# A change to a kernel

A Trainium2 kernel in raw Bass. Each change is traced through the code before it is run; then its result is given, and at the end why.

## The inputs

From the reference program:

~~~python
D_MODEL = 1024
BATCH = 1
SEQ = 512
DEPTH = 1
HEAD_DIM = 64
ATTN_WIDTH = D_MODEL // 2
N_ATTN_HEADS = ATTN_WIDTH // HEAD_DIM
N_KV_HEADS = 2
KV_WIDTH = N_KV_HEADS * HEAD_DIM
WINDOW = 128
BLOCK = 128
ROPE_THETA = 500000.0
ROTARY_DIM = HEAD_DIM // 4
POOL_WINDOWS = (2, 4, 8, 16)
N_POOL_GROUPS = len(POOL_WINDOWS)
POOL_WIDTH = D_MODEL // 2
POOL_GROUP_WIDTH = POOL_WIDTH // N_POOL_GROUPS
MIX_WIDTH = ATTN_WIDTH + POOL_WIDTH
IN_WIDTH = ATTN_WIDTH + 2 * KV_WIDTH + POOL_WIDTH
D_FF = 2816
EPS = 1e-6
DEPTH_2 = 2
CHUNK = 64
ROPE_THETA_2 = 10000.0
A_Q_HEADS = (D_MODEL // 2) // HEAD_DIM
A_KV_HEADS = A_Q_HEADS // 4
A_WINDOW = 128
A_PREV_CHUNKS = A_WINDOW // CHUNK
B_KEY_DIM = 128
B_VAL_DIM = 128
B_HEADS = (D_MODEL // 2) // B_VAL_DIM
B_BLOCK = 32
C_HEADS = D_MODEL // HEAD_DIM
C_PREV_CHUNKS = 8
REL_CLIP = 128
CONV_WIDTH = 3
A_Q_DIM = A_Q_HEADS * HEAD_DIM
A_KV_DIM = A_KV_HEADS * HEAD_DIM
B_QK_DIM = B_HEADS * B_KEY_DIM
B_V_DIM = B_HEADS * B_VAL_DIM
def setup_inputs(seed=0):
    out = dict(first_inputs(seed))
    for name, value in second_inputs(seed + 1).items():
        if name != "x":
            out[name + "_2"] = value
    return out
def setup_inputs(seed=0):
    import zlib
    import numpy as np
    out = dict(_drawn_inputs(seed))
    spreads = {}
    factors = {'sink_logits': 64.0, 'even_sinks_2': 64.0, 'hgrn_norm_w_2': 7.749, 'ffn_conv_b_2': 3.335}
    for name, (base, spread) in spreads.items():
        noise = np.random.default_rng([zlib.crc32(name.encode()), seed]).standard_normal(out[name].shape)
        drawn = base * np.exp(spread * noise) if base else spread * noise
        out[name] = jnp.asarray(drawn.astype(out[name].dtype))
    for name, factor in factors.items():
        out[name] = (out[name] * factor).astype(out[name].dtype)
    return out
~~~

## The kernel

This version passes the check below. Parts that the changes do not touch are left out, as marked.

~~~python
import concourse.bass as bass
import numpy as np
from concourse import mybir
from contextlib import ExitStack
F32 = mybir.dt.float32
F32R = mybir.dt.float32r
U32 = mybir.dt.uint32
U16 = mybir.dt.uint16
ALU = mybir.AluOpType
ACT = mybir.ActivationFunctionType
P = 128
T = 512
D = 1024
KD = D // P
F = 2816
KF = F // P
# ... lines 17 to 21 left out
HALF = T // 2
# ... lines 23 to 31 left out
SEVEN = ("up1", "up2", "up3", "up4")
PLAIN = 6
QUAD = KD // 2 * P
# ... lines 35 to 48 left out
    def __init__(self, name, kind, pairs, groups, evac, first=0, lead=0):
        self.name, self.kind, self.pairs, self.groups, self.evac = name, kind, pairs, groups, evac
# ... lines 51 to 69 left out
    _s.q0, _s.g0, _s.p0 = _q, _g, _p
# ... lines 71 to 76 left out
BY = {s.name: s for s in STAGES}
# ... lines 78 to 117 left out
def repeat(eng, n, body, first=0, last=0):
# ... lines 119 to 130 left out
def build(nc, x_t, vecs, weights, mixer_consts, pool_tab, small_consts, pool_w, sinks, rel_bias, out_t, scratch, skew, stop=None):
# ... lines 132 to 134 left out
    with ExitStack() as ctx:
        base = nc.sbuf_base
        place = [(base + 31) // 32 * 32]
        ROOM = T * 4
        def at(name, shape, dt, offset):
            return nc.alloc_sbuf_tensor_at(name, shape, dt, offset=offset)
# ... lines 141 to 144 left out
        def sem(name):
            return ctx.enter_context(nc.semaphore(name))
        act_at = place[0]
# ... lines 148 to 158 left out
        prod = new("prod", T)
# ... lines 160 to 173 left out
        proj = at("proj", [P, 24 * T], F32, act_at)
        mconst = at("mconst", [P, 2 * T + 384], F32, act_at + 24 * ROOM)
        swapped = at("swapped", [P, T], F32, act_at + 27 * ROOM)
# ... lines 177 to 180 left out
        squares = at("squares", [P, KD * T], F32, act_at)
        squares0 = at("squares0", [P, KD * T], F32, act_at + 32 * ROOM)
        squares1 = at("squares1", [P, KD * T], F32, act_at + 16 * ROOM)
# ... lines 184 to 189 stand in the diff
        xq32 = at("xq32", [P, 14 * XQ], F32, act_at + 32 * ROOM)
        open_hi = at("open_hi", [P, PAIR], F32R, x_at + 8 * ROOM)
        open_lo = at("open_lo", [P, PAIR], F32R, x_at + 12 * ROOM)
        y = at("y", [P, KD * T], F32, x_at)
        up_at = lambda n, words, k: at(n, [P, words], F32, act_at + k * ROOM)
        pool_at = act_at + 14 * ROOM
        pw = at("pw", [P, 4 * P], F32, pool_at)
        ptab = at("ptab", [P, 4 * TAIL], F32, pool_at + ROOM)
        csum = at("csum", [P, T + 1 + 2 * PAD], F32, pool_at + 6 * ROOM)
        pool_e = at("pool_e", [P, T + 1], F32, pool_at + 8 * ROOM)
# ... lines 200 to 209 left out
        s_t, reset, o_norm, o_sq = sq, gated, gate, prod
# ... lines 211 to 215 left out
        mask3 = at("mask3", [P, P], F32, spare_at)
        weigh_words, turned_words = weigh[:, :].bitcast(U16), turned[:, :].bitcast(U16)
        halves = at("halves", [P, 8 * T], U16, halves_at)
        crossed = [at(f"crossed{k}", [P, 4 * T], U16, o) for k, o in enumerate((sq_at, act_at + 26 * ROOM))]
# ... lines 220 to 223 left out
        raw_landed = [sem(f"raw_landed{k}") for k in range(2)]
# ... lines 225 to 257 left out
        ssum_ready = sem("ssum_ready")
# ... lines 259 to 334 left out
        hg_gated = sem("hg_gated")
        xq_sum, xq_hi_ready, xq_ready = sem("xq_sum"), sem("xq_hi_ready"), sem("xq_ready")
        seven_done = sem("seven_done")
        seven_kept = sem("seven_kept")
# ... lines 339 to 345 stand in the diff
        h_sum, h_std, h_inv = tiny[:, 232:236], tiny[:, 236:240], tiny[:, 244:248]
        lb_m, lb_e, lb_s, lb, lb_rest = (tiny[:, 192 + 8 * k:200 + 8 * k] for k in range(5))
        IN, OUT = ("in1", "in2"), ("out1", "out2")
        def key_bias(n, lo, nk):
            off = (lo - (n - 1)) * P
            return mask[:, off:off + nk * P]
        def pool_gpsimd(eng):
            for g, w in enumerate(POOL_WINDOWS):
# ... lines 354 to 358 left out
                eng.tensor_tensor(pool_e[:, :], csum[:, PAD + half:PAD + half + T + 1], csum[:, PAD - half:PAD - half + T + 1],
                                  ALU.subtract).then_inc(csum_used, 1)
# ... lines 361 to 365 left out
                eng.tensor_tensor(own, gated[:, :], own, ALU.subtract).then_inc(pool_diff, 1)
# ... lines 367 to 446 left out
        def pair_load_act(eng, step):
# ... lines 448 to 452 left out
            eng.dma_start(raw[:, q % 2 * PAIR:(q % 2 + 1) * PAIR], weights[st.name][q - st.q0]).then_inc(raw_landed[q % 2], 16)
        def slot_act(eng, i):
# ... lines 455 to 466 left out
            if s == 0 and 0 <= c < KD:
                eng.wait_ge(w_weighed, NPARTS * (c + 1))
                eng.activation(chunk(mix_hi, c), pair_bank(c), ACT.Copy).then_inc(w_mix_hi, 1)
# ... lines 470 to 477 left out
        def slot_dve(eng, i, link, between=lambda: None):
# ... lines 479 to 515 left out
            if s == 0 and 0 <= c < KD:
                eng.wait_ge(w_mix_hi, c + 1)
                eng.tensor_tensor(chunk(mix_lo, c), pair_bank(c), chunk(mix_hi, c).bitcast(F32), ALU.subtract).then_inc(w_mix, 1)
# ... lines 519 to 627 left out
        def grouped_act(eng, a, i):
            u0 = a * GSTEPS[0]
            u = i - 2
            if 0 <= u < GSTEPS[a]:
# ... lines 632 to 636 left out
                eng.activation(g_turned_at(a, u)[:, :, 0:w], both[:, :, 0:w], ACT.Copy).then_inc(g_copied, 1)
            c = mixed_at(a, i)
            if c is not None:
                eng.wait_ge(g_weighed, u0 + len(GPARTS[a]) * (c + 1))
                eng.activation(chunk(mix_hi, c), pair_bank(c), ACT.Copy).then_inc(mix_hi_ready, 1)
# ... lines 642 to 649 left out
        def grouped_dve(eng, a, i, link):
# ... lines 651 to 675 left out
            if c is not None:
                eng.wait_ge(mix_hi_ready, KD * a + 4 + c + 1)
                eng.tensor_tensor(chunk(mix_lo, c), pair_bank(c), chunk(mix_hi, c).bitcast(F32), ALU.subtract).then_inc(mix_ready, 1)
# ... lines 679 to 694 left out
        def rope_dve(eng, a, j):
# ... lines 696 to 701 left out
            eng.tensor_tensor(prod[:, :], swapped[:, :], sin, ALU.mult).then_inc(g_rope_read, 1)
            eng.wait_ge(g_rope_read, r + 1)
            eng.wait_ge(rope_cos, r + 1)
            eng.tensor_tensor(tile_at(a, j), up[:, :], prod[:, :], ALU.add).then_inc(g_rope_done, 1)
# ... lines 706 to 775 left out
        def hgrn_act(eng, g):
# ... lines 777 to 797 left out
            if 0 <= hd < 4 and e == 7:
                eng.wait_ge(hg_tp, 2 * hd + 1)
                eng.activation(chunk(hf, hd), bank(O_BANK), ACT.Copy).then_inc(hg_tb, 1)
            if 0 <= hd < 4 and e == 13:
                eng.wait_ge(hg_tp, 2 * hd + 2)
                eng.activation(chunk(hv, hd), bank(O_BANK), ACT.Copy).then_inc(hg_ta, 1)
# ... lines 804 to 814 left out
            if 0 <= hd < 4 and e == 15:
                eng.wait_ge(hg_gated, hd + 1)
                eng.activation(chunk(mix_hi, 4 + hd), chunk(hg, hd), ACT.Copy).then_inc(mix_hi_ready, 1)
        def hgrn_begin_dve(eng, link):
# ... lines 819 to 822 left out
            eng.tensor_tensor(lb_m[:, 4:8], lb1, lb_s[:, 0:4], ALU.subtract).then_inc(lb_ready, 1)
# ... lines 824 to 827 left out
        def hgrn_dve(eng, g, link):
# ... lines 829 to 849 left out
            if g == 57:
                eng.wait_ge(hg_cum, 1)
                cum = hc[:, :].rearrange("p (b l) -> p b l", l=HGRN_BLOCK)
                eng.tensor_tensor(hf.rearrange("p (b l) -> p b l", l=HGRN_BLOCK),
                                  cum[:, :, HGRN_BLOCK - 1:HGRN_BLOCK].to_broadcast([P, 4 * NHB, HGRN_BLOCK]), cum,
                                  ALU.subtract).then_inc(hg_diff, 1)
# ... lines 856 to 927 left out
        def tail_product(m, hf):
            return (gate, gated, prod, up)[m % 4] if hf else (gate, gated, prod)[m % 3]
# ... lines 930 to 961 left out
        def quad(t, n, count=1):
            return t[:, n * QUAD:(n + count) * QUAD]
# ... lines 964 to 966 left out
            return slice((7 + n) * XQ, (7 + n + count) * XQ)
        def seven_index(st, f):
            return SEVEN.index(st.name) * (KF - PLAIN) + f - PLAIN
# ... lines 970 to 975 stand in the diff
        def first_piece(t, j):
            w = KD * P // X_LOADS
            return t[:, 0:PAIR].rearrange("p (a k) -> p a k", a=2)[:, :, j * w:(j + 1) * w]
        @block.sync
        def _(sp):
            for st in stages:
                src = weights[st.name]
                def load(i, s, st=st, src=src):
# ... lines 984 to 986 left out
                    if st.kind == "in":
                        n = PAIR
                        a = src[i * 2 + s] if isinstance(i, int) else src[bass.ds(i * 2 + s, 1)].rearrange("a p w -> (a p) w")
                    else:
# ... lines 991 to 993 left out
                        a = src[m] if isinstance(i, int) else src[bass.ds(m, 1)].rearrange("a p w -> (a p) w")
                        a = a[:, c0:c0 + n]
                    if st.q0 == 0 and s == 0 and isinstance(i, int) and i == 0:
                        w = KD * T // X_LOADS
                        for j in range(X_LOADS):
                            done = raw_landed[0] if j == X_LOADS - 1 else first_landed[j]
# ... lines 1000 to 1006 left out
                    sp.dma_start(raw[:, slot * PAIR:slot * PAIR + n], a).then_inc(raw_landed[slot], 16)
# ... lines 1008 to 1054 left out
        def _(pe):
# ... lines 1056 to 1060 left out
            def mean_squares(r):
                pe.wait_ge(small_landed, 16)
                pe.wait_ge(ssum_ready, KD * (r + 1))
# ... lines 1064 to 1076 left out
            def mean_half(hf, st):
                apart = 2 if hf and st.name in OUTS_HALVED else 1
                if hf:
                    pe.wait_ge(ssum_ready, KD * (st.stat + 1) - apart)
                    pe.wait_ge(sq_ready, KD * (st.stat + 1))
                else:
                    if st.name in DOWNS:
                        pe.wait_ge(ssum_ready, KD * st.stat + KD - 1)
# ... lines 1085 to 1087 left out
                for b in (2 * hf, 2 * hf + 1):
                    own = bank(STATS_BANK)[:, b:b + 1]
                    ins = pe.matmul(own, ssum[:, b * P:(b + 1) * P], mean_d[:, 0:1], start=True, stop=False)
                    if b % 2:
                        ins.then_inc(ssum_ready if hf else a_sum, apart)
# ... lines 1093 to 1179 left out
            def first_pair_pe(st):
                before = stages[stages.index(st) - 1]
# ... lines 1182 to 1184 left out
                for hf in range(2):
                    for k in range(KD):
                        if hf == 0 and k == 0 and not gated_pair:
                            pe.wait_ge(lo_rounded, q + 1)
                            pe.wait_ge(evacuated, st.g0 - 1)
                            pe.wait_ge(a_evac, halves_up_to(before))
# ... lines 1191 to 1220 left out
            def values_pe(st):
                before = BY["down3"]
                n0, q = HALVED.index(before.name), st.q0
                for hf in range(2):
                    for kk in range(4):
                        if hf == 0 and kk == 0:
                            pe.wait_ge(lo_rounded, q + 1)
                            pe.wait_ge(evacuated, st.g0 - 1)
                            pe.wait_ge(a_evac, halves_up_to(before))
# ... lines 1230 to 1315 left out
            def seven_pe(st, f):
                n, q = seven_index(st, f), st.q0 + f
                ra, rb, rc = seven_banks(st, f)
# ... lines 1319 to 1342 left out
                pe.wait_ge(w_sum_lo_ready, 3 * n + 1)
                quarter(ra, of_sum(0), 4, False).then_inc(seven_done, 1)
                quarter(rb, of_pair(8), 1, True).then_inc(seven_done, 1)
                pe.wait_ge(seven_kept, 3 * n + 2)
                pe.wait_ge(w_sum_lo_ready, 3 * n + 2)
                quarter(ra, of_sum(1), 5, False).then_inc(seven_done, 1)
                pe.wait_ge(seven_kept, 3 * n + 3)
                pe.wait_ge(w_sum_lo_ready, 3 * n + 3)
                quarter(rb, of_sum(2), 3, False).then_inc(seven_done, 1)
# ... lines 1352 to 1393 left out
            def weave_out_pe(pe, st, a):
                for g in range(1, KD * KD // (2 if a else 1) + 1):
# ... lines 1396 to 1408 left out
                    elif end:
# ... lines 1410 to 1413 left out
            for st in stages:
# ... lines 1415 to 1421 left out
                    split_pe(pe, st)
                elif st.name in OUT:
                    weave_out_pe(pe, st, OUT.index(st.name))
                elif st.kind == "in":
# ... lines 1426 to 1432 stand in the diff
                            slot = (st.q0 + s) % 2
                            opens = isinstance(i, int) and i == 0 and s == 0 and not mixed
                            if opens and halves:
# ... lines 1436 to 1445 left out
                            elif i:
                                pe.wait_ge(evacuated, st.g0)
                            for k in range(KD):
# ... lines 1449 to 1470 left out
                                if s == 1 and isinstance(i, int) and i == 0 and not mixed:
                                    if k == stats_at:
# ... lines 1473 to 1507 left out
        def round_weights(eng, q, i, per):
            slot = q % 2
            wait(eng, raw_landed[slot], 16 * (q // 2 + 1) + 8 * per * i)
# ... lines 1511 to 1513 left out
            eng.activation(w_hi[:, w], raw[:, w], ACT.Copy).then_inc(hi_rounded, 1)
        def round_piece(eng, piece):
            if piece:
                q, p = piece
                if p == 0:
                    eng.wait_ge(raw_landed[q % 2], 16 * (q // 2 + 1))
                    eng.wait_ge(pair_done, q - 1)
                w = piece_of(q, p)
                eng.activation(w_hi[:, w], raw[:, w], ACT.Copy).then_inc(hi_piece, 1)
# ... lines 1523 to 1530 left out
        def rest_weights(eng, q, i, per):
            slot = q % 2
            wait(eng, hi_rounded, whole_rounds(q) + per * i)
            n = PAIR_TILES[q] * P
            w = slice(slot * PAIR, slot * PAIR + n)
            eng.tensor_tensor(w_lo[:, w], raw[:, w], w_hi[:, w].bitcast(F32), ALU.subtract).then_inc(lo_rounded, 1)
        def square(eng, r, m, src, parity):
            wait_act(eng, ssum_ready, KD * r + m - 1)
            eng.activation(chunk(sq, parity), src, ACT.Square).then_inc(sq_ready, 1)
        def add_square(eng, r, m, parity):
            wait(eng, sq_ready, KD * r + m + 1)
            wait(eng, ssum_ready, KD * r + m)
            eng.tensor_tensor(ssum[:, :], ssum[:, :], chunk(sq, parity), ALU.add).then_inc(ssum_ready, 1)
        def square_apart(eng, r, m):
            eng.activation(chunk(squares_at(r), m), chunk(h, m), ACT.Square).then_inc(sq_ready, 1)
        def sum_squares(eng, r, link):
# ... lines 1547 to 1551 left out
            eng.tensor_tensor(ssum[:, :], own[:, 0:T], own[:, T:2 * T], ALU.add).then_inc(ssum_ready, KD)
        def round_x(eng, n, m, col):
            eng.activation(chunk(x_source(n), m), chunk(h, m), ACT.Copy, scale=column(vec, col + m)).then_inc(x_hi_ready, 1)
        def rest_x(eng, n, m, col):
            wait(eng, x_hi_ready, KD * n + m + 1)
            eng.scalar_tensor_tensor(chunk(x_source(n), KD + m), chunk(h, m), column(vec, col + m),
                                     chunk(x_source(n), m).bitcast(F32), ALU.mult, ALU.subtract).then_inc(x_ready, 1)
        @block.scalar
        def _(eng):
# ... lines 1561 to 1563 left out
            def square_half(st, hf, m=KD - 1):
                before = halves_up_to(st) - KD + m
                if hf == 0:
                    eng.wait_ge(a_evac, before + 1)
                    if st.name in DOWNS:
                        eng.wait_ge(ssum_ready, KD * st.stat + m - 1)
                    elif m >= 2:
                        eng.wait_ge(a_sum, before - 1)
                else:
                    eng.wait_ge(evacuated, st.g0 + st.groups - KD + m + 1)
                    eng.wait_ge(ssum_ready, KD * st.stat + m - 1)
                src = half_chunk(h if st.evac == "add" else y, m, hf)
                eng.activation(half_chunk(sq, m % 2, hf), src, ACT.Square).then_inc(sq_ready if hf else a_sq, 1)
# ... lines 1577 to 1591 left out
            def break_out_act(st, bar):
                q = st.q0 + st.pairs
                for m in range(KD):
                    if m < 3:
                        round_piece(eng, (q - 1, m + 1))
                    elif m < 7:
                        if m == 3:
                            eng.wait_ge(raw_landed[q % 2], 16 * (q // 2 + 1))
# ... lines 1600 to 1608 left out
            def next_weights_piece(st, q, p):
                if p == 0:
                    eng.wait_ge(raw_landed[(q + 1) % 2], 16 * ((q + 1) // 2 + 1))
# ... lines 1612 to 1660 left out
            def break_act(st, bar):
                q = st.q0 + st.pairs
                eng.wait_ge(raw_landed[(q - 1) % 2], 16 * ((q - 1) // 2 + 1))
                eng.wait_ge(pair_done, q - 2)
                for part in range(2):
                    eng.activation(last_part(w_hi, q - 1, part), last_part(raw, q - 1, part), ACT.Copy)\
# ... lines 1667 to 1670 left out
                if not ends:
                    eng.wait_ge(raw_landed[q % 2], 16 * (q // 2 + 1))
                    eng.activation(tile_half(w_hi, q, 1), tile_half(raw, q, 1), ACT.Copy).then_inc(tile1_hi, 1)
                square_half(st, 0)
                root_half(st, 0)
                if ends:
                    square_half(st, 1)
                    root_half(st, 1)
                    for m in (1, 3, 5, 7):
                        eng.wait_ge(tail_pe, m // 2 + 1)
                        eng.activation(half_chunk(h, m, 1), tail_bank(st, m)[:, cols(1)], ACT.Copy).then_inc(tail_act, 1)
                    return
                eng.wait_ge(pair_done, q - 1)
                eng.activation(tile_half(w_hi, q, 0), tile_half(raw, q, 0), ACT.Copy).then_inc(hi_rounded, 1)
                (value_chunks_act if st.name == "down3" else chunks_act)(st, bar, q)
            def first_tap(st, f):
                layer = SEVEN.index(st.name) - 2
# ... lines 1688 to 1692 left out
                eng.wait_ge(gate_ready, f0 + 1 + f)
                wait(eng, prod_ready, f0 + f)
                eng.activation(gated[:, :], gate[:, :], ACT.Silu if f0 < 2 * KF else ACT.Gelu).then_inc(gated_ready, 1)
# ... lines 1696 to 1702 stand in the diff
                w = slice(q % 2 * PAIR, (q % 2 + 1) * PAIR)
                eng.activation(w_hi[:, w], raw[:, w], ACT.Copy).then_inc(hi_rounded, 1)
# ... lines 1705 to 1716 stand in the diff
            def round_act(st, f, f0):
                a = SEVEN.index(st.name)
                last = (KF - PLAIN) * (a + 1) - 1
                if f < 4:
                    eng.wait_ge(w_sum_lo_ready, 3 * (last + 1))
                elif f < 10:
# ... lines 1723 to 1726 left out
                eng.activation(chunk(act, act_hi(f)), own_act(f), ACT.Copy).then_inc(prod_hi, 1)
            def round_quarters(a, *groups):
                for j in groups:
                    eng.wait_ge(xq_sum, a + 1)
                    c, count = 2 * j, min(2, 7 - 2 * j)
                    eng.activation(xq[:, xq_hi_at(c, count)], xq32[:, xq_lo_at(c, count)], ACT.Copy).then_inc(xq_hi_ready, 1)
            def plain_act(st, f, f0):
                a, conv = SEVEN.index(st.name), st.evac == "conv"
# ... lines 1735 to 1739 left out
                if conv and f < PLAIN - 1:
# ... lines 1741 to 1752 left out
            def seven_act(st, f, f0):
                nxt, a = f + 1, SEVEN.index(st.name)
# ... lines 1755 to 1758 left out
                ra, rb, _ = seven_banks(st, f)
                more = nxt < KF
                if st.evac == "conv" and f > PLAIN:
                    silu(f - 1, f0)
                wait(eng, fourth_ready, n)
                keep(prod[:, 0:HALF], ra, 6 * n + 1)
                if f == PLAIN and st.evac == "silu":
                    silu(f - 1, f0)
                if f == PLAIN and st.evac == "conv":
                    first_tap(st, f - 1)
                if more:
                    round_pair_summed(st, nxt)
                else:
                    round_weights(eng, st.q0 + KF, 0, 0)
                    for j in range(2):
                        round_act(st, j, f0)
# ... lines 1775 to 1786 stand in the diff
                    round_sum(st, nxt, 2)
                    return
                if more:
                    round_sum(st, nxt, 1)
                    round_sum(st, nxt, 2)
                else:
                    for j in range(3, 8 if st.evac == "silu" else 6):
                        round_act(st, j, f0)
                    if st.evac == "conv":
# ... lines 1796 to 1799 left out
                if not more:
# ... lines 1801 to 1806 left out
            eng.activation(tiny[:, 250:251], vec[:, 0:1], ACT.Copy)
            for j in range(X_LOADS):
                last = j == X_LOADS - 1
                eng.wait_ge(raw_landed[0] if last else first_landed[j], 16)
                eng.activation(first_piece(w_hi, j), first_piece(raw, j), ACT.Copy).then_inc(hi_rounded if last else first_hi, 1)
# ... lines 1812 to 1814 left out
            eng.wait_ge(raw_landed[1], 16)
            for p in range(4):
                eng.activation(k_piece(w_hi, 1, p), k_piece(raw, 1, p), ACT.Copy).then_inc(hi_rounded if p == 3 else second_hi, 1)
            for m in range(KD):
                square_apart(eng, 0, m)
            for st in stages:
                if st.name in IN:
                    a = IN.index(st.name)
                    end = KD * st.groups
                    for g in range(1, end + 1):
# ... lines 1825 to 1835 left out
                        if g == end - 12:
                            eng.wait_ge(g_v_ps, a + 1)
                            eng.activation(g_vtok[a][:, :], pair_bank(0), ACT.Copy).then_inc(g_v_done, 1)
# ... lines 1839 to 1857 left out
                if st.name == "in3":
                    for g in range(1, IN3_STEPS + 1):
# ... lines 1860 to 1868 left out
                        if 41 <= g <= 44 or 61 <= g <= 64:
# ... lines 1870 to 1877 left out
                            eng.activation(chunk(v_tok, NB * fh + n), bank(b), ACT.Copy, scale=inv4[:, n:n + 1]).then_inc(w_v_done, 1)
# ... lines 1879 to 1905 left out
                def pair_step(i, s, per, st=st, f0=f0):
# ... lines 1907 to 1926 left out
                    if st.evac in ("silu", "conv"):
                        wait_act(eng, prod_ready, f0 + 1 + f)
                        eng.activation(chunk(act, f), prod[:, :], ACT.Copy).then_inc(prod_hi, 1)
# ... lines 1930 to 1951 left out
        def _(eng):
# ... lines 1953 to 1981 left out
            def add_square_half(st, hf, m=KD - 1):
                before = halves_up_to(st) - KD + m
                if hf:
                    eng.wait_ge(sq_ready, KD * st.stat + m + 1)
                    eng.wait_ge(ssum_ready, KD * st.stat + m)
                else:
                    eng.wait_ge(a_sq, before + 1)
                    if st.name in DOWNS:
                        eng.wait_ge(ssum_ready, KD * st.stat + m)
                    else:
                        eng.wait_ge(a_sum, before)
                eng.tensor_tensor(ssum[:, cols(hf)], ssum[:, cols(hf)], half_chunk(sq, m % 2, hf), ALU.add)\
                    .then_inc(ssum_ready if hf else a_sum, 1)
# ... lines 1995 to 2000 left out
            def scale_half(st, bar, m, hf):
# ... lines 2002 to 2030 left out
                if not hf and m % 3 == 2 and bar["x_index"] is None:
                    eng.wait_ge(a_scaled, KD * post + m + 1)
                    own = half_chunk(h, m, hf)
                    eng.tensor_tensor(own, own, prod[:, cols(hf)], ALU.add).then_inc(tail_dve, 1)
# ... lines 2035 to 2088 left out
            def value_chunks_dve(st, bar, q):
                order = tiles_in_order(st)
                for i in range(len(order) + 2):
# ... lines 2092 to 2097 left out
                    if i == 1:
                        eng.wait_ge(hi_rounded, whole_rounds(q))
                        eng.tensor_tensor(tile_half(w_lo, q, 0), tile_half(raw, q, 0), tile_half(w_hi, q, 0).bitcast(F32),
                                          ALU.subtract).then_inc(lo_rounded, 1)
# ... lines 2102 to 2110 left out
            def second_half_dve(st, bar, q):
# ... lines 2112 to 2124 left out
                eng.tensor_tensor(ssum[:, :], own[:, 0:T], own[:, T:2 * T], ALU.add).then_inc(ssum_ready, KD)
            def break_dve(st, bar):
                q, n = st.q0 + st.pairs, DOWNS.index(st.name)
                eng.wait_ge(last_hi, n + 1)
                eng.tensor_tensor(last_part(w_lo, q - 1, 0), last_part(raw, q - 1, 0), last_part(w_hi, q - 1, 0).bitcast(F32),
                                  ALU.subtract).then_inc(last_lo, 1)
# ... lines 2131 to 2138 left out
                eng.tensor_tensor(last_part(w_lo, q - 1, 1), last_part(raw, q - 1, 1), last_part(w_hi, q - 1, 1).bitcast(F32),
                                  ALU.subtract).then_inc(lo_rounded, 1)
                add_square(eng, st.stat, KD - 2, 0)
                ends = bar["x_index"] is None
                if not ends:
                    eng.wait_ge(tile1_hi, n + 1)
                    link(eng.tensor_tensor(tile_half(w_lo, q, 1), tile_half(raw, q, 1), tile_half(w_hi, q, 1).bitcast(F32), ALU.subtract))
# ... lines 2146 to 2159 left out
                for m in range(KD + 2):
                    if m < KD:
                        scale_half(st, bar, m, 0)
                    if m == 1:
                        eng.wait_ge(hi_rounded, whole_rounds(q))
                        eng.tensor_tensor(tile_half(w_lo, q, 0), tile_half(raw, q, 0), tile_half(w_hi, q, 0).bitcast(F32),
                                          ALU.subtract).then_inc(lo_rounded, 1)
# ... lines 2167 to 2174 left out
                second_half_dve(st, bar, q)
            def sum_pair(st, f):
                n, q = seven_index(st, f), st.q0 + f
                own = raw[:, q % 2 * PAIR:(q % 2 + 1) * PAIR]
# ... lines 2179 to 2185 stand in the diff
                    eng.wait_ge(w_summed, summed(st, f, 1))
                    eng.tensor_tensor(u1, u1, u2, ALU.add).then_inc(w_summed, 1)
                    eng.wait_ge(w_summed, summed(st, f, 2))
                eng.tensor_tensor(quad(w_sum, 0), g1, u1, ALU.add).then_inc(w_summed, 1)
            def fourth_sum(st, f):
                q = st.q0 + f
                eng.wait_ge(w_summed, summed(st, f, 3))
# ... lines 2193 to 2199 stand in the diff
                eng.tensor_tensor(chunk(act, act_lo(f)), own_act(f), chunk(act, act_hi(f)).bitcast(F32), ALU.subtract)\
                    .then_inc(act_ready, 1)
            def gated_product(st, f, f0):
                eng.wait_ge(gated_ready, f0 + f + 1)
                if f < PLAIN:
                    eng.wait_ge(evacuated, st.g0 + f + 1)
                    eng.tensor_tensor(own_act(f), gated[:, :], own_act(f), ALU.mult).then_inc(prod_ready, 1)
                    return
                ra, _, _ = seven_banks(st, f)
                eng.wait_ge(pair_done, st.q0 + f + 1)
                eng.scalar_tensor_tensor(own_act(f)[:, 0:HALF], ra, -1.0, gated[:, 0:HALF], ALU.mult, ALU.mult).then_inc(evacuated, 1)
                eng.wait_ge(fourth_ready, seven_index(st, f) + 1)
                eng.scalar_tensor_tensor(own_act(f)[:, HALF:T], up[:, HALF:T], -1.0, gated[:, HALF:T], ALU.mult, ALU.mult)\
                    .then_inc(prod_ready, 1)
            def scaled_quarters(st):
                for k in range(KD):
# ... lines 2216 to 2219 left out
                    ins = eng.scalar_tensor_tensor(to, own, column(vec, SEVEN_NORM[SEVEN.index(st.name)] + k), by,
                                                   ALU.mult, ALU.mult)
                link(ins)
            def sum_quarters(st, part):
                x11, x21, x12, x22, s2, s1, s4 = (xq32[:, xq_lo_at(c)] for c in range(7))
                if part == 0:
                    link(eng.tensor_tensor(s1, x22, x21, ALU.subtract))
                    link(eng.scalar_tensor_tensor(s2, s1, -1.0, x11, ALU.mult, ALU.subtract))
                else:
                    eng.tensor_tensor(x21, x11, x21, ALU.subtract)
                    eng.scalar_tensor_tensor(s4, x12, -1.0, s2, ALU.mult, ALU.subtract).then_inc(xq_sum, 1)
            def rest_quarters(st, j):
                a, c, count = SEVEN.index(st.name), 2 * j, min(2, 7 - 2 * j)
                eng.wait_ge(xq_hi_ready, 4 * a + j + 1)
                eng.tensor_tensor(xq[:, xq_lo_at(c, count)], xq32[:, xq_lo_at(c, count)],
                                  xq[:, xq_hi_at(c, count)].bitcast(F32), ALU.subtract).then_inc(xq_ready, 1)
            def other_taps(st, f):
                layer = SEVEN.index(st.name) - 2
# ... lines 2238 to 2244 left out
            def conv_dve(st, f, f0):
                n, nxt = seven_index(st, f), f + 1
                ra, rb, rc = seven_banks(st, f)
                more = nxt < KF
                other_taps(st, f - 1)
                if f > PLAIN:
                    rest_sum(st, f, 2)
                if more:
                    sum_pair(st, nxt)
                if f > PLAIN:
                    gated_product(st, f - 1, f0)
                if more:
                    fourth_sum(st, nxt)
                eng.wait_ge(seven_kept, 3 * n + 1)
# ... lines 2259 to 2270 stand in the diff
                eng.wait_ge(seven_done, 6 * n + 5)
                wait(eng, prod_ready, f0 + f if f > PLAIN else f0)
                eng.tensor_tensor(up[:, HALF:T], ra, prod[:, HALF:T], ALU.add).then_inc(fourth_ready, 1)
                if not more:
# ... lines 2275 to 2283 stand in the diff
                    other_taps(st, f)
                    rest_act(st, 5, f0)
            def plain_dve(st, f, f0):
                conv = st.evac == "conv"
                b = 5 if f == 0 else 2 * ((st.g0 + f) % 2)
                eng.wait_ge(pair_done, st.q0 + f + 1)
                if conv:
# ... lines 2291 to 2296 left out
                if f == 3 and conv:
                    sum_quarters(st, 1)
                if 0 < f < PLAIN - 2:
                    rest_weights(eng, st.q0 + f + 2, 0, 0)
                if f == PLAIN - 2:
                    rest_weights(eng, st.q0 + PLAIN, 0, 0)
                    rest_sum(st, PLAIN, 0)
                if f == 1:
                    gated_product(st, 0, f0)
                if conv and f < PLAIN - 1:
                    other_taps(st, f)
                if f == 1:
                    scaled_quarters(st)
                    if not conv:
                        sum_quarters(st, 0)
                        sum_quarters(st, 1)
                if f == 2 and conv:
# ... lines 2314 to 2316 left out
                if 0 < f < PLAIN - 1:
                    gated_product(st, f, f0)
# ... lines 2319 to 2328 left out
            def seven_dve(st, f, f0):
# ... lines 2330 to 2335 left out
                n, nxt = seven_index(st, f), f + 1
                ra, rb, rc = seven_banks(st, f)
                more = nxt < KF
# ... lines 2339 to 2354 left out
                eng.tensor_tensor(up[:, HALF:T], ra, prod[:, HALF:T], ALU.add).then_inc(fourth_ready, 1)
# ... lines 2356 to 2361 left out
                eng.tensor_tensor(gate[:, HALF:T], rb, up[:, 0:HALF], ALU.add).then_inc(gate_ready, 1)
# ... lines 2363 to 2392 left out
            for st in stages:
                if st.name in IN:
# ... lines 2395 to 2398 left out
                    for g in range(1, end + 1):
# ... lines 2400 to 2427 left out
                        if a == 0 and g in (26, 34, 42, 50):
                            p = (g - 26) // KD
                            eng.wait_ge(mix_hi_ready, p + 1)
                            eng.scalar_tensor_tensor(chunk(mix_lo, 4 + p), bank(4 + p), column(vec, COL["pool_scale"] + p),
                                                     chunk(mix_hi, 4 + p).bitcast(F32), ALU.mult, ALU.subtract).then_inc(mix_ready, 1)
# ... lines 2433 to 2511 left out
                if st.kind == "in" and st.evac in ("silu", "conv", "project"):
# ... lines 2513 to 2515 left out
                    eng.wait_ge(rstd_ready, ("up1", "in1", "up2", "in2", "up3", "in3", "up4").index(st.name) + 1)
# ... lines 2517 to 2535 left out
                def pair_step(i, s, per, st=st, f0=f0, conv0=conv0, layer=layer):
# ... lines 2537 to 2541 left out
                    if st.evac in ("silu", "conv"):
# ... lines 2543 to 2564 left out
                        eng.tensor_tensor(prod[:, :], gated[:, :], up[:, :], ALU.mult).then_inc(prod_ready, 1)
# ... lines 2566 to 2584 left out
                    if st.evac not in ("silu", "conv"):
                        next_weights(i, s, per)
                    if st.evac in ("silu", "conv"):
                        wait(eng, prod_hi, f0 + 1 + f)
                        eng.tensor_tensor(chunk(act, KF + f), prod[:, :], chunk(act, f).bitcast(F32), ALU.subtract)\
                            .then_inc(act_ready, 1)
                if st.name in SEVEN:
# ... lines 2592 to 2594 left out
                elif st.woven:
                    pass
                elif st.kind == "in":
# ... lines 2598 to 2613 left out
        def _(eng):
# ... lines 2615 to 2620 left out
            eng.wait_ge(far_ready, 1)
            eng.dma_start(scratch[:, 0:3 * P], shifted[0:16, 2:2 + 3 * P]).then_inc(table_landed, 16)
            eng.wait_ge(table_landed, 48)
            eng.dma_start(skew.rearrange("h (p w) -> h p w", w=5 * P + 1)[:, :, 0:5 * P],
# ... lines 2625 to 2641 stand in the diff
                        sums_by_transfer(st, f)
                if st.name == "in3":
                    eng.wait_ge(pair_done, st.q0)
                    eng.dma_start(mask3[:, :], mixer_consts[2][:, 2 * T:2 * T + P]).then_inc(const_landed, 16)
# ... lines 2646 to 2766 left out
~~~

## The check

Each version is built for the chip and then run in the instruction-level simulator with its race detector on. The run must end, and the outputs must be finite and agree with the reference within bounds. A version can fail by a data race, a semaphore race, a deadlock, NaN or inf, wrong values, a read of memory that it has not written, or a refusal by the build. The simulator fills memory that was never written with NaN and refuses most reads of bytes that still belong to an earlier tile.

## Change 1, to the kernel above

~~~diff
--- before.py
+++ after.py
@@ -184,6 +184,7 @@
         x_open = at("x_open", [P, 2 * KD * T], F32R, act_at)
         act32 = at("act32", [P, KF * T], F32, act_at)
         w_sum = at("w_sum", [P, 3 * QUAD], F32, act_at + 22 * ROOM)
+        w_sum_odd = at("w_sum_odd", [P, QUAD], F32, act_at + 31 * ROOM)
         w_sum_hi = at("w_sum_hi", [P, 3 * QUAD], F32R, act_at + 25 * ROOM)
         w_sum_lo = at("w_sum_lo", [P, 3 * QUAD], F32R, act_at + 28 * ROOM)
         xq = at("xq", [P, 14 * XQ], F32R, act_at + 32 * ROOM)
@@ -339,7 +340,7 @@
         w_summed = sem("w_summed")
         w_sum_hi_ready, w_sum_lo_ready = sem("w_sum_hi_ready"), sem("w_sum_lo_ready")
         fourth_ready = sem("fourth_ready")
-        third_landed, copy_landed, fifth_landed = sem("third_landed"), sem("copy_landed"), sem("fifth_landed")
+        third_landed, copy_landed, fifth_landed = ([sem(f"{name}_landed{k}") for k in range(2)] for name in ("third", "copy", "fifth"))
         NEG, ROW, INV = (tiny[:, 16 * k:16 * (k + 1)] for k in range(3))
         std4, inv4 = tiny[:, 112:116], tiny[:, 116:120]
         sink_col, neg_sink, decay = tiny[:, 80:96], tiny[:, 96:112], tiny[:, 128:192]
@@ -970,6 +971,13 @@
         def summed(st, f, count):
             n, whole = seven_index(st, f), 2 * (KF - PLAIN)
             return 4 * n + count if n < whole else 4 * whole + 2 * (n - whole) + count - 2
+        def turn(st, f):
+            before = (KF - PLAIN) // 2 * (SEVEN.index(st.name) - 2)
+            return 16 * (before + (f - PLAIN) // 2 + 1)
+        def sum_at(st, f, c):
+            if c == 1 and st.evac == "conv" and f % 2:
+                return w_sum_odd[:, :]
+            return quad(w_sum, c)
         def seven_banks(st, f):
             b = 2 * ((st.g0 + f) % 2)
             return bank(b)[:, 0:HALF], bank(b + 1)[:, 0:HALF], bank(5 + f % 2)[:, 0:HALF]
@@ -1426,7 +1434,7 @@
                     mixed = st.evac in ("add", "hold")
                     r_hi, r_lo = (mix_hi, mix_lo) if mixed else (x_source(st.x_index)[:, 0:KD * T], x_source(st.x_index)[:, KD * T:])
                     ready = (mix_ready, KD * ("out1", "out2", "out3").index(st.name)) if mixed else (x_ready, KD * st.x_index)
-                    stats_at = {"up1": 5, "up2": 2, "up3": 3, "up4": 3}[st.name]
+                    stats_at = {"up1": 5, "up2": 2, "up3": 4, "up4": 4}[st.name]
                     halves = st.name in ("up3", "up4")
                     def body(i, u=2, st=st, r_hi=r_hi, r_lo=r_lo, ready=ready, mixed=mixed, stats_at=stats_at, halves=halves):
                         for s in range(u):
@@ -1696,7 +1704,7 @@
             def round_pair_summed(st, f):
                 n, q = seven_index(st, f), st.q0 + f
                 if st.evac == "conv":
-                    eng.wait_ge(third_landed, 16 * (n - 2 * (KF - PLAIN) + 1))
+                    eng.wait_ge(third_landed[f % 2], turn(st, f))
                 else:
                     eng.wait_ge(w_summed, summed(st, f, 2))
                 eng.wait_ge(pair_done, q - 1)
@@ -1705,12 +1713,12 @@
             def round_sum(st, f, c):
                 n = seven_index(st, f)
                 if st.evac == "conv" and c == 1:
-                    eng.wait_ge(fifth_landed, 16 * (n - 2 * (KF - PLAIN) + 1))
+                    eng.wait_ge(fifth_landed[f % 2], turn(st, f))
                 else:
                     eng.wait_ge(w_summed, summed(st, f, (3, 4, 4)[c]))
                 if n:
                     eng.wait_ge(seven_done, 6 * (n - 1) + (3, 5, 6)[c])
-                eng.activation(quad(w_sum_hi, c), quad(w_sum, c), ACT.Copy).then_inc(w_sum_hi_ready, 1)
+                eng.activation(quad(w_sum_hi, c), sum_at(st, f, c), ACT.Copy).then_inc(w_sum_hi_ready, 1)
             def keep(to, own, done):
                 eng.wait_ge(seven_done, done)
                 eng.activation(to, own, ACT.Copy).then_inc(seven_kept, 1)
@@ -1775,12 +1783,14 @@
                 wait(eng, prod_ready, f0 + f if f > PLAIN else f0)
                 keep(up[:, 0:HALF], ra, 6 * n + 3)
                 if f == PLAIN and st.evac == "conv":
+                    keep(prod[:, HALF:T], rb, 6 * n + 4)
                     silu(f - 1, f0)
                 if more:
                     round_sum(st, nxt, 0)
                 else:
                     round_act(st, 2, f0)
-                keep(prod[:, HALF:T], rb, 6 * n + 4)
+                if not (f == PLAIN and st.evac == "conv"):
+                    keep(prod[:, HALF:T], rb, 6 * n + 4)
                 if st.evac == "conv" and more:
                     round_sum(st, nxt, 1)
                     first_tap(st, f)
@@ -2179,7 +2189,7 @@
                 g1, _, u1, u2 = (quad(own, k) for k in range(4))
                 wait(eng, w_sum_lo_ready, 3 * n)
                 if st.evac == "conv":
-                    eng.wait_ge(third_landed, 16 * (n - 2 * (KF - PLAIN) + 1))
+                    eng.wait_ge(third_landed[f % 2], turn(st, f))
                 else:
                     eng.wait_ge(raw_landed[q % 2], 16 * (q // 2 + 1))
                     eng.tensor_tensor(quad(w_sum, 1), g1, u1, ALU.add).then_inc(w_summed, 1)
@@ -2193,7 +2203,7 @@
                 eng.tensor_tensor(quad(w_sum, 2), quad(w_sum, 0), quad(raw[:, q % 2 * PAIR:(q % 2 + 1) * PAIR], 1), ALU.add).then_inc(w_summed, 1)
             def rest_sum(st, f, c):
                 eng.wait_ge(w_sum_hi_ready, 3 * seven_index(st, f) + c + 1)
-                eng.tensor_tensor(quad(w_sum_lo, c), quad(w_sum, c), quad(w_sum_hi, c).bitcast(F32), ALU.subtract)\
+                eng.tensor_tensor(quad(w_sum_lo, c), sum_at(st, f, c), quad(w_sum_hi, c).bitcast(F32), ALU.subtract)\
                     .then_inc(w_sum_lo_ready, 1)
             def rest_act(st, f, f0):
                 eng.wait_ge(prod_hi, f0 + f + 1)
@@ -2259,12 +2269,11 @@
                 eng.wait_ge(seven_done, 6 * n + 2)
                 eng.wait_ge(gate_ready, f0 + f)
                 eng.tensor_tensor(shifted[:, 2:2 + HALF], rc, prod[:, 0:HALF], ALU.add)
-                rest_weights(eng, st.q0 + nxt, 0, 0)
-                if f == PLAIN:
-                    gated_product(st, f - 1, f0)
-                elif more:
+                if f > PLAIN:
+                    rest_weights(eng, st.q0 + nxt, 0, 0)
+                if f > PLAIN and more:
                     rest_sum(st, nxt, 0)
-                else:
+                if not more:
                     for j in range(3):
                         rest_act(st, j, f0)
                 eng.wait_ge(seven_kept, 3 * n + 3)
@@ -2275,9 +2284,12 @@
                     for j in range(3, 5):
                         rest_act(st, j, f0)
                 if f == PLAIN:
-                    rest_sum(st, nxt, 0)
+                    rest_weights(eng, st.q0 + nxt, 0, 0)
                 eng.wait_ge(seven_done, 6 * n + 6)
                 eng.tensor_tensor(shifted[:, 2 + HALF:], rb, up[:, 0:HALF], ALU.add).then_inc(u_ready, 1)
+                if f == PLAIN:
+                    rest_sum(st, nxt, 0)
+                    gated_product(st, f - 1, f0)
                 if more:
                     rest_sum(st, nxt, 1)
                 else:
@@ -2625,17 +2637,20 @@
                           scratch[:, None, :].to_broadcast([16, P, 5 * P])).then_inc(table_landed, 16)
             def sums_by_transfer(st, f):
                 n, q = seven_index(st, f), st.q0 + f
-                j = n - 2 * (KF - PLAIN)
                 own, src = raw[:, q % 2 * PAIR:(q % 2 + 1) * PAIR], weights[st.name][f]
-                eng.wait_ge(raw_landed[q % 2], 16 * (q // 2 + 1))
-                eng.dma_start(quad(own, 2), quad(own, 3), accum_op=ALU.add).then_inc(third_landed, 16)
                 if f == PLAIN:
                     eng.wait_ge(ssum_ready, KD * (st.stat + 1))
-                else:
-                    eng.wait_ge(w_sum_lo_ready, 3 * n - 1)
-                eng.dma_start(quad(w_sum, 1), quad(src, 0)).then_inc(copy_landed, 16)
-                eng.wait_ge(copy_landed, 16 * (j + 1))
-                eng.dma_start(quad(w_sum, 1), quad(src, 2), accum_op=ALU.add).then_inc(fifth_landed, 16)
+                    copy_gate(st, f)
+                eng.wait_ge(raw_landed[q % 2], 16 * (q // 2 + 1))
+                eng.dma_start(quad(own, 2), quad(own, 3), accum_op=ALU.add).then_inc(third_landed[f % 2], 16)
+                eng.wait_ge(copy_landed[f % 2], turn(st, f))
+                eng.dma_start(sum_at(st, f, 1), quad(src, 2), accum_op=ALU.add).then_inc(fifth_landed[f % 2], 16)
+                if f + 1 < KF:
+                    if f > PLAIN:
+                        eng.wait_ge(w_sum_lo_ready, 3 * n - 1)
+                    copy_gate(st, f + 1)
+            def copy_gate(st, f):
+                eng.dma_start(sum_at(st, f, 1), quad(weights[st.name][f], 0)).then_inc(copy_landed[f % 2], 16)
             for st in stages:
                 if st.name in ("up3", "up4"):
                     for f in range(PLAIN, KF):
~~~

### Trace

1. Hunks in order.
- `w_sum_odd`, [P, QUAD] F32, is placed at room 31 of `act_at`.
- `third_landed`, `copy_landed` and `fifth_landed` become lists of two semaphores.
- `turn` and `sum_at` are added: thresholds per parity, and the buffer for sum 1.
- `stats_at` goes from 3 to 4 for up3 and up4.
- `round_pair_summed`, `round_sum`, `sum_pair` and `rest_sum` use the new names.
- In `seven_act` at f=6 (conv), the keep of `prod[:, HALF:T]` moves ahead of `silu(5)` and `round_sum(7,0)`.
- In `conv_dve(6)`, `rest_weights`, `rest_sum(7,0)` and `gated_product(5)` move later.
- `sums_by_transfer` issues the gate copy one pair ahead.

2. Space. QUAD = 8//2*128 = 512 words = 2048 B, and ROOM = 512*4 = 2048 B. `w_sum` covers rooms 22 to 24, `w_sum_hi` 25 to 27, `w_sum_lo` 28 to 30, and `xq` starts at 32. Room 31 is exactly one QUAD and touches none of these. `act32` ends with room 21. The new tensor grows nothing, since later rooms are already in use.

3. Who else holds room 31? `squares1` covers 16 to 23, `squares0` starts at 32, `mconst` starts at 24 and spans 1408 words (to 26), and `swapped` is 27. The split activations from `act_hi`/`act_lo` may land in 31; those maps are left out. The printed guard in `round_act` for f<4 is `w_sum_lo_ready, 3 * (last + 1)`. That value follows the last DVE read of `w_sum_odd` (f=21, odd, c=1, value 3*last+2). Later f take left-out waits, but DVE and ACT reach them after that point in their programs. Mixer tenants of room 31 are left out; the first write comes after `ssum_ready, KD * (st.stat + 1)`, the final count of the squares behind the preceding out stage, so that stage's matmuls and evacuations are past.

4. Thresholds. KF-PLAIN = 16. For up3 (index 2), f=6 gives 16*(0+0+1)=16 on semaphore 0, f=7 gives 16 on semaphore 1, f=8 gives 32 on 0, and f=21 gives 16*(7+1)=128 on 1. For up4, f=6 gives 16*(8+0+1)=144 on 0. Each parity gets eight DMAs per stage, so the counts agree.

5. Can two DMAs share a semaphore in flight? The Trainium skill's DMA page warns that the fill of a later one can then satisfy an earlier wait. `copy_landed[0]` for f=8 is issued in iteration 7, after copy 6 was waited for in iteration 6. `fifth_landed[0]` for f=8 follows copy 8, which waits `w_sum_lo_ready, 3 * n - 1` with n of f=7, that is 3*n6+2, so `rest_sum(6,1)` is done. That needed `w_sum_hi_ready` from `round_sum(6,1)`, which waited for fifth 6. `third_landed[0]` for 8 needs slot reload 8, hence pair 6's weights rounded out of that slot, hence third 6 consumed. Each semaphore carries one transfer at a time.

6. Buffer reuse. The same value 3*n6+2 covers both the ACT read and the DVE read of `quad(w_sum, 1)` for pair 6 before copy 8 overwrites it. For f=7 the copy is issued in iteration 6 without the `w_sum_lo_ready` wait: room 31 has no reader yet in up3. In up4 its last readers were up3's f=21 and whatever used the room since, all behind up4's `ssum_ready`. Last trip: f=20 issues copy 21, and f=21 issues none because `f + 1 < KF` fails. The accumulate waits `copy_landed[f % 2]` for its own destination, so copy and accumulate are ordered. Copy f+1 running beside accumulate f touches the other room. The add stays on the Pool queue, as an accumulating DMA must.

7. Could gpsimd starve the rest? `third` for f+1 sits behind `rest_sum(f-1,1)` once f > PLAIN. For f+1=8 that is `rest_sum(6,1)`, due before `sum_pair(7)`, which waits `w_sum_lo_ready, 3n`. The consumers of third 8 are `sum_pair(8)` in `conv_dve(7)` and `round_pair_summed(8)` in `seven_act(7)`, so no circle. For f=6, `third` now follows the whole `ssum_ready`. Vector raises that in `second_half_dve`, behind the preceding out stage and ahead of pair 6, and loads for pair 6 do not need gpsimd.

8. `stats_at` 4. The statistics matmuls enter pair 1 after one more k. Pair 0 in `first_pair_pe` runs all k, so x chunks are there before pair 1. Does any producer of pair 1's k=3 or k=4 operands wait on the statistics? The x split of up3 and up4 (`round_x_half`, `rest_x_half`) uses only `h`, `vec` and its own high half. up1 already takes 5 of 8, though its operands are fed differently, so it proves nothing alone. The left-out body lines are not guessed at.

9. ACT at f=6, n=n6. The order is keep prod low (done 6n+1, kept 3n+1), `first_tap(5)`, `round_pair_summed(7)`, keep up low (done 6n+3, kept 3n+2), keep prod high (done 6n+4, kept 3n+3), `silu(5)`, `round_sum(7,0)`. PE raises 6n+4 with `quarter(rb, of_pair(8), 1, True)` before it waits for kept 3n+2, so the early keep can finish. PE then writes `ra` while ACT reads `rb`: different banks. PE returns to `rb` only after kept 3n+3. The count order of `seven_kept` is preserved.

10. Does the early write to `prod[:, HALF:T]` hit a reader? It formerly followed `silu(5)`, hence `other_taps(5)`. The low half was already written before `first_tap(5)`, and the earlier stage's high-half reader is covered by `wait(eng, fourth_ready, n)`. `other_taps` is left out in part, but a full-width use of prod there would clash with the low-half keep as well. The copy out is fp32 from PSUM, legal on ScalarE.

11. DVE at f=6: `other_taps(5)`, `sum_pair(7)`, `fourth_sum(7)`, shifted low, wait kept 3n+3, wait done 6n+5, write `up` high, `rest_weights(7)`, wait done 6n+6, shifted high, `rest_sum(7,0)`, `gated_product(5)`, `rest_sum(7,1)`. PE's seven quarters of pair 6 use the tiles and sums of pair 6 only, so none of them waits on the delayed `rest_weights(7)`. `round_sum(7,0)` needs `w_summed` from `fourth_sum` or `sum_pair`, both earlier on DVE, and done 6n+3. `round_sum(7,1)` needs fifth 7 and done 6n+5. No cycle appears.

12. Late `gated_product(5)`. It waits `gated_ready` f0+6 from `silu(5)`, which waits `gate_ready` f0+6 (`other_taps(5)`) and `prod_ready` f0+5, raised at plain f=4. ACT's next overwrite of `gated`, `silu(6)`, waits `prod_ready` f0+6, which this product raises. The `prod_ready` wait at f=6 is only f0, so nothing inside `conv_dve(6)` needs it earlier. In `conv_dve(7)`, `wait prod_ready f0+7` follows `gated_product(6)`.

13. End trips. For f=21, `f > PLAIN` keeps `rest_weights` for the next stage, `more` is false so `rest_sum` is skipped, and `if not more` runs `rest_act` 0 to 2 as before. At f=7 and f=20 the path equals the old `elif more`.

14. Semaphore supply: three more are allocated against the 256 on the core, of which some are reserved. The full list is left out, so the total cannot be formed.

15. Forecast: no fault follows from the printed lines. The riskiest new access is the gate copy into room 31 for f=7, issued with only the `ssum_ready` wait; that wait in the f=6 iteration closes the stage start, and `w_sum_lo_ready, 3 * n - 1` closes the later trips. What remains is a hidden tenant of room 31, or the semaphore total. A pass is expected.

Verdict before the run: it passes the check (chance of passing: 80 in 100).

### Result

The version passed the check. It also gave the right result on a Trainium2 chip.

## Why change 1 passed

A near version failed with a semaphore race:

~~~text
SemaphoreRace: Pool (I-22321) increments semaphore 245:third_landed from 16 to 32 and is not ordered after Activation (I-15512)'s wait for it >= 16, which can be met by Pool (I-22316) (incremented it to 16) and also by this update: on hardware the wait may pass after either.
~~~

From that version to this one (the hunks that bear on the fault; 3 others are left out):

~~~diff
--- before.py
+++ after.py
@@ -341,5 +341,5 @@
         w_sum_hi_ready, w_sum_lo_ready = sem("w_sum_hi_ready"), sem("w_sum_lo_ready")
         fourth_ready = sem("fourth_ready")
-        third_landed, copy_landed, fifth_landed = sem("third_landed"), sem("copy_landed"), sem("fifth_landed")
+        third_landed, copy_landed, fifth_landed = ([sem(f"{name}_landed{k}") for k in range(2)] for name in ("third", "copy", "fifth"))
         NEG, ROW, INV = (tiny[:, 16 * k:16 * (k + 1)] for k in range(3))
         std4, inv4 = tiny[:, 112:116], tiny[:, 116:120]
@@ -972,4 +972,7 @@
             n, whole = seven_index(st, f), 2 * (KF - PLAIN)
             return 4 * n + count if n < whole else 4 * whole + 2 * (n - whole) + count - 2
+        def turn(st, f):
+            before = (KF - PLAIN) // 2 * (SEVEN.index(st.name) - 2)
+            return 16 * (before + (f - PLAIN) // 2 + 1)
         def sum_at(st, f, c):
             if c == 1 and st.evac == "conv" and f % 2:
@@ -1702,5 +1705,5 @@
                 n, q = seven_index(st, f), st.q0 + f
                 if st.evac == "conv":
-                    eng.wait_ge(third_landed, 16 * (n - 2 * (KF - PLAIN) + 1))
+                    eng.wait_ge(third_landed[f % 2], turn(st, f))
                 else:
                     eng.wait_ge(w_summed, summed(st, f, 2))
@@ -2187,5 +2190,5 @@
                 wait(eng, w_sum_lo_ready, 3 * n)
                 if st.evac == "conv":
-                    eng.wait_ge(third_landed, 16 * (n - 2 * (KF - PLAIN) + 1))
+                    eng.wait_ge(third_landed[f % 2], turn(st, f))
                 else:
                     eng.wait_ge(raw_landed[q % 2], 16 * (q // 2 + 1))
@@ -2641,7 +2643,7 @@
                     copy_gate(st, f)
                 eng.wait_ge(raw_landed[q % 2], 16 * (q // 2 + 1))
-                eng.dma_start(quad(own, 2), quad(own, 3), accum_op=ALU.add).then_inc(third_landed, 16)
-                eng.wait_ge(copy_landed, 16 * (j + 1))
-                eng.dma_start(sum_at(st, f, 1), quad(src, 2), accum_op=ALU.add).then_inc(fifth_landed, 16)
+                eng.dma_start(quad(own, 2), quad(own, 3), accum_op=ALU.add).then_inc(third_landed[f % 2], 16)
+                eng.wait_ge(copy_landed[f % 2], turn(st, f))
+                eng.dma_start(sum_at(st, f, 1), quad(src, 2), accum_op=ALU.add).then_inc(fifth_landed[f % 2], 16)
                 if f + 1 < KF:
                     if f > PLAIN:
~~~

The weakest place is the Pool queue's early work: in trip f=6 no `w_sum_lo_ready` wait stands between pair 6's add and pair 7's. With one `third_landed`, pair 7's add raises it from 16 to 32 while Activation may still stand at its wait for >= 16. The message names that pair (I-22321 against I-15512). The wait is the one in `round_pair_summed` for pair 6: it is the only Activation wait on `third_landed`, and the old threshold `16 * (n - 2 * (KF - PLAIN) + 1)` is 16 only for up3's f=6.

`third_landed[f % 2]` with `turn(st, f)` sends pair 6 to semaphore 0 and pair 7 to semaphore 1, 16 each. Semaphore 0 next moves for pair 8. By then trip 7 has passed `eng.wait_ge(w_sum_lo_ready, 3 * n - 1)`, which is 3*n6+2, with n6 the index of pair 6. That count comes from `rest_sum(6, 1)`. It needs `rest_sum(6, 0)` before it, whose sum is written by `sum_pair(6)` on Vector. In `plain_dve`, `rest_weights(eng, st.q0 + PLAIN, 0, 0)` stands before `rest_sum(st, PLAIN, 0)` and waits for `hi_rounded`, which `round_pair_summed` raises after its own wait. So both waits for pair 6's add are over. The deciding rule lies behind the message: an increment that a wait did not count must be ordered after that wait or after the increments it counted, and pair 7's was ordered after neither. The DMA page warns likewise of two in-flight DMAs sharing a semaphore.

The old kernel also kept one semaphore and passed; there pair 6's gate copy was issued behind pair 6's add on the same queue, and Pool waited for that copy's `copy_landed` before pair 7's add. The new version also ran correctly on the chip; the near one on a chip: not run.

The trace in hindsight. The forecast was right. Step 5 decided it: per parity, pair 8's transfers come only after pair 6's are consumed. Step 4's thresholds recount correctly: 16, 16, 32, 128, then 144 for up4. Step 5 did not ask what a single semaphore would have allowed between pairs 6 and 7. Steps 3, 8 and 14 left room 31's other tenants, the statistics position and the semaphore total open; the pass settles these for the check, and the correct chip run agrees. Step 5's slot reload and step 12's reliance on `other_taps(5)` rested on left-out lines.

To carry over. When transfers on one queue are issued a pair ahead, check that each semaphore's next increment is ordered after every engine's wait on its previous value, or after the increments which that wait counted. With one semaphore per parity, the test is against the transfer two pairs earlier.
